# A change to a kernel

A Trainium2 kernel in Tile. Each change is traced through the code before it is run; then its result is given, and at the end why.

## The inputs

From the reference program:

~~~python
D_MODEL = 1024
BATCH = 1
SEQ = 4096
DEPTH = 1
HEAD_DIM = 64
ATTN_WIDTH = D_MODEL // 2
N_ATTN_HEADS = ATTN_WIDTH // HEAD_DIM
SG_WIDTH = D_MODEL // 2
SG_GROUP_DIM = 64
N_SG_GROUPS = SG_WIDTH // SG_GROUP_DIM
SG_CHUNK = 128
MEM_WIDTH = D_MODEL // 2
N_MEM_HEADS = 4
MEM_HEAD_DIM = MEM_WIDTH // N_MEM_HEADS
N_MEM = 256
D_MIX = ATTN_WIDTH + SG_WIDTH + MEM_WIDTH
IN_WIDTHS = (ATTN_WIDTH, ATTN_WIDTH, ATTN_WIDTH, ATTN_WIDTH,
             2 * SG_WIDTH, SG_WIDTH,
             MEM_WIDTH, MEM_WIDTH)
IN_WIDTH = sum(IN_WIDTHS)
DILATED_CONFIGS = ((128, 1), (512, 4), (2048, 16))
BAND_BLOCK = 64
N_REL_BUCKETS = 32
REL_MAX_DISTANCE = 1024
EPS = 1e-6
NEG_BIG = -1e30
kernel_name = "hybrid_dilated_sgu_memory_layer"
_first_inputs = setup_inputs
_narrow_inputs = setup_inputs
~~~

The reference program's inputs, by name, type and shape:

~~~text
x: float32 [1, 4096, 1024]
mem: float32 [1, 256, 1024]
norm_g: float32 [1, 1024]
mem_norm_g: float32 [1, 1024]
w_in: float32 [1, 1024, 4608]
sg_ln_g: float32 [1, 512]
sg_ln_b: float32 [1, 512]
sg_w: float32 [1, 8, 128, 128]
sg_b: float32 [1, 8, 128]
w_mem_kv: float32 [1, 1024, 1024]
w_out: float32 [1, 1536, 1024]
rel_bias: float32 [32, 8]
final_norm_g: float32 [1024]
~~~

## The kernel

This version passes the check below. Parts that the changes do not touch are left out, as marked.

~~~python
import math
from contextlib import ExitStack
import numpy as np
import concourse.bass as bass
import concourse.tile as tile
from concourse import mybir
from concourse.masks import make_identity
F32 = mybir.dt.float32
F32R = mybir.dt.float32r
AF = mybir.ActivationFunctionType
ALU = mybir.AluOpType
AX = mybir.AxisListType
PSUM = bass.MemoryType.PSUM
DRAM = bass.MemoryType.DRAM
S = 4096
D = 1024
KT = 8
P = 128
TT = 512
NT = S // TT
NR = 16
NI = 256
HI = 128
NH = 8
HD = 64
CFG = (1, 4, 16)
EPS = 1e-6
NEG = -1e30
RL = 384
def f(ap):
    return ap.bitcast(F32)
def sig(t, r4):
    return t.rearrange("p (u a b i) -> p a u i b", a=4, b=4, i=4)[:, r4]
def nat(t, r4):
    return t.rearrange("p (u i b a) -> p a u i b", a=4, b=4, i=4)[:, r4]
class Builder:
    def __init__(self, ctx, tc, a):
        self.ctx, self.tc, self.nc, self.a = ctx, tc, tc.nc, a
        nc = self.nc
        self.const = ctx.enter_context(tc.tile_pool(name="const", bufs=1))
        self.dram = ctx.enter_context(tc.tile_pool(name="dram", bufs=1, space=DRAM))
        c = self.const
        self.ident = c.tile([P, P], F32, name="ident")
        make_identity(nc, self.ident)
        self.mhalf = c.tile([P, 8], F32, name="mhalf")
        nc.gpsimd.memset(self.mhalf, -1.0)
        nc.scalar.activation(self.mhalf, self.mhalf, AF.Copy, scale=0.5)
        self.g_in = c.tile([P, KT], F32, name="g_in")
        nc.sync.dma_start(self.g_in, a["norm_gT"])
        self.g_q = c.tile([P, KT], F32, name="g_q")
        nc.vector.tensor_scalar_mul(self.g_q, self.g_in, HD ** -0.5)
        self.g_mem = c.tile([P, KT], F32, name="g_mem")
        nc.sync.dma_start(self.g_mem, a["mem_norm_gT"])
        self.rs_x = c.tile([P, S // P], F32, name="rs_x")
        self.rs_m = c.tile([P, 2], F32, name="rs_m")
        def dt(name, shape):
            t = self.dram.tile(shape, F32, name=name)
            setattr(self, name, t)
        dt("qH", [512, S])
        dt("qL", [512, S])
        dt("kH", [512, S])
        dt("kL", [512, S])
        dt("v1", [S, NH * 2 * HD])
        dt("v4", [S, NH * 2 * HD])
        dt("vF", [S, NH * HD])
        dt("rD", [1, S])
        dt("rM", [1, 256])
        dt("ysg", [S, 512])
        dt("ymT", [512, S])
        dt("GT", [512, S])
        dt("oH", [512, S])
        dt("oL", [512, S])
        dt("lD", [NH, S])
        dt("iD", [NH, S])
        dt("rowD", [3, NH, RL])
        dt("tabD", [NH, P, 3 * 256])
    def after(self, inst, prev):
        if prev is not None:
            self.tc.add_manual_dep(inst.ins, prev.ins.name, mybir.DependencyInfo(mybir.DependencyClass.NoSync, mybir.DependencyReason.DATA),
                                   reason="order")
    def rsqrt(self, out, ss, n, pool):
        nc = self.nc
        w = ss.shape[1]
        t = pool.tile([P, 8], F32, name="rsq_t", tag="rsq_t", bufs=2)
        nc.vector.tensor_scalar(t[:, :w], ss, 1.0 / n, EPS, ALU.mult, ALU.add)
        nc.gpsimd.tensor_tensor(out, t[:, :w], self.mhalf[:, :w], ALU.pow)
    def bias_tables(self, p, pp):
        nc, a = self.nc, self.a
        rb = p.tile([33, NH], F32, name="rb", bufs=1)
        nc.sync.dma_start(rb[:32], a["rel_bias"])
        nc.gpsimd.memset(rb[32:33], NEG)
        for c in range(3):
            oh = p.tile([33, RL], F32, name="oh", bufs=2)
            nc.sync.dma_start(oh, a["onehot"][:, c, :])
            yield
            ps = pp.tile([P, 512], F32, name="btps", tag="misc", bufs=1)
            nc.tensor.matmul(ps[:NH, :RL], rb, oh, start=True, stop=True)
            rows = p.tile([NH, RL], F32, name="rows", bufs=2)
# ... lines 99 to 101 left out
        for i in range(3 * NH + 2):
            yield
            if i < 3 * NH:
                c, h = divmod(i, NH)
                raws[i] = p.tile([P, 256], F32, name="btraw", bufs=3)
                src = self.rowD[c, h]
                nc.sync.dma_start(raws[i], bass.AP(src.tensor, src.offset, [[1, P], [1, 256]]))
            if i >= 2:
                c, h = divmod(i - 2, NH)
                nr = NR // CFG[c]
                tab = p.tile([P, 256], F32, name="bttab", bufs=2)
# ... lines 113 to 123 left out
    def load_w_kt(self, i, src, g, kt):
        nc = self.nc
        pool = self.px if i == 0 else self.pw
        raw = self.px.tile([P, 512], F32, name="raw", tag="raw", bufs=5)
        nc.sync.dma_start(raw, src[kt * P:(kt + 1) * P, :])
        h = pool.tile([P, 512], F32R, name="wh", tag="wh%d" % i, bufs=8)
        lo = pool.tile([P, 512], F32R, name="wl", tag="wl%d" % i, bufs=8)
        nc.scalar.activation(h, raw, AF.Copy, scale=g[:, kt:kt + 1])
        nc.vector.scalar_tensor_tensor(lo, raw, g[:, kt:kt + 1], f(h), ALU.mult, ALU.subtract)
        return h, lo
    def load_w(self, i, src, g):
        hl = [self.load_w_kt(i, src, g, kt) for kt in range(KT)]
        return [x[0] for x in hl], [x[1] for x in hl]
    def w_in(self, c):
        return self.a["w_in"][:, c:c + 512]
    def load_x_kt(self, src, kt, n=TT):
        nc = self.nc
        raw = self.px.tile([P, 512], F32, name="raw", tag="raw", bufs=5)
        nc.sync.dma_start(raw[:, :n], src[kt * P:(kt + 1) * P, :])
        h = self.px.tile([P, TT], F32R, name="xh", tag="xh", bufs=10)
        lo = self.px.tile([P, TT], F32R, name="xl", tag="xl", bufs=10)
        nc.scalar.copy(h[:, :n], raw[:, :n])
        nc.vector.tensor_sub(lo[:, :n], raw[:, :n], f(h[:, :n]))
        return h, lo
    def load_x(self, src, n=TT):
        hl = [self.load_x_kt(src, kt, n) for kt in range(KT)]
        return [x[0] for x in hl], [x[1] for x in hl]
    def mm3(self, out, pairs):
        nc = self.nc
        n = len(pairs)
        for i, ((lh, ll), (rh, rl)) in enumerate(pairs):
            nc.tensor.matmul(out, lh, rh, start=i == 0, stop=False)
            nc.tensor.matmul(out, lh, rl, start=False, stop=False)
            nc.tensor.matmul(out, ll, rh, start=False, stop=i == n - 1)
    def proj_T(self, ps, W, X, cb, n=TT):
        c = slice(cb * P, (cb + 1) * P)
        self.mm3(ps[:, :n], [((W[0][k][:, c], W[1][k][:, c]), (X[0][k][:, :n], X[1][k][:, :n])) for k in range(KT)])
    def proj_N(self, ps, W, X, st):
        c = slice(st * P, (st + 1) * P)
        self.mm3(ps, [((X[0][k][:, c], X[1][k][:, c]), (W[0][k], W[1][k])) for k in range(KT)])
    def split(self, pool, src, shape, tag, bufs, scale=None):
        nc = self.nc
        h = pool.tile(shape, F32R, name=tag + "h", tag=tag + "h", bufs=bufs)
        lo = pool.tile(shape, F32R, name=tag + "l", tag=tag + "l", bufs=bufs)
        nc.scalar.copy(h, src)
        nc.vector.tensor_sub(lo, src, f(h))
        return h, lo
    def proj_T_outer(self, pss, W, X, cbs, mid=None):
        for k in range(KT):
            for ps, cb in zip(pss, cbs):
                c = slice(cb * P, (cb + 1) * P)
                for i, (l, r) in enumerate(((W[0][k][:, c], X[0][k]), (W[0][k][:, c], X[1][k]), (W[1][k][:, c], X[0][k]))):
                    self.nc.tensor.matmul(ps, l, r, start=k == 0 and i == 0, stop=k == KT - 1 and i == 2,
                                          skip_group_check=True)
    def pass_a(self):
        nc, tc, a = self.nc, self.tc, self.a
        with tc.tile_pool(name="pa", bufs=2, reuse_waits="tile") as p, \
                tc.tile_pool(name="ppa", bufs=2, space=PSUM, reuse_waits="tile") as pp:
            def acc():
                return pp.tile([P, 512], F32, name="acc", tag="acc", bufs=7)
            def values(T, X, rs):
                for j in range(4):
                    ps = acc()
                    self.proj_N(ps, self.Wv, X, j)
                    t = p.tile([P, TT], F32, name="t")
                    nc.vector.tensor_scalar_mul(t, ps, rs[:, j:j + 1])
                    vt = p.tile([P, NH, 2, HD], F32R, name="vt")
                    tv = t.rearrange("p (h e) -> p h e", e=HD)
                    nc.scalar.copy(vt[:, :, 0, :], tv)
                    nc.vector.tensor_sub(vt[:, :, 1, :], tv, f(vt[:, :, 0, :]))
                    tok = slice(T * TT + j * P, T * TT + (j + 1) * P)
                    vv = f(vt).rearrange("p h s e -> p (h s e)")
                    nc.sync.dma_start(self.v1[tok, :], vv)
                    for u in range(2):
                        U = 8 * T + 2 * j + u
# ... lines 199 to 201 left out
                        nc.sync.dma_start(bass.AP(self.vF.tensor, self.vF.offset + U * 4 * 512,
                                                  [[NI * 512, 16], [512, 4], [1, 512]]), t[hp])
            def mem_rstd():
                ss = p.tile([P, 4], F32, name="ss")
                for j in range(2):
                    self.sumsq(p, ss, j, a["mem"][j * P:(j + 1) * P, :])
                self.rsqrt(self.rs_m, ss[:, :2], D, p)
            bt = self.bias_tables(p, pp)
            for T in range(NT):
# ... lines 211 to 215 left out
                else:
                    X = self.load_x(xs)
                ss = p.tile([P, 4], F32, name="ss")
# ... lines 219 to 227 left out
                rsb = self.bcast(p, pp.tile([P, 512], F32, name="pr", tag="misc", bufs=1), rs, 4)
# ... lines 229 to 232 left out
                rsn = p.tile([1, TT], F32, name="rsn")
# ... lines 234 to 239 left out
                for W, done, dh, dl in ((Wq, pq, self.qH, self.qL), (Wk, pk, self.kH, self.kL)):
                    for cb in range(4):
# ... lines 242 to 246 left out
                        t = p.tile([P, TT], F32, name="t")
# ... lines 248 to 262 left out
    def sumsq(self, p, ss, j, src):
        xn = p.tile([P, D], F32, name="xn")
        self.nc.sync.dma_start(xn, src)
        self.nc.scalar.activation(xn, xn, AF.Square, accum_out=ss[:, j:j + 1])
    def bcast(self, p, pr, rs, n):
        for j in range(n):
            self.nc.tensor.matmul(pr[:, j * P:(j + 1) * P], rs[:, j:j + 1].broadcast_to([P, P]), self.ident,
                                  start=True, stop=True)
        rsb = p.tile([P, TT], F32, name="rsb", bufs=2)
        self.nc.scalar.copy(rsb[:, :n * P], pr[:, :n * P])
        return rsb
    def pass_b(self):
        nc, tc, a = self.nc, self.tc, self.a
        w_in = a["w_in"]
        with tc.tile_pool(name="pb", bufs=1, reuse_waits="tile") as p, tc.tile_pool(name="ppb", bufs=2, space=PSUM, reuse_waits="tile") as pp:
            rsn = p.tile([P, S // P], F32, name="rsn")
            nc.sync.dma_start(rsn, self.rD.rearrange("a (c p) -> p (a c)", p=P), allow_slow_non_contiguous=True)
            raw = p.tile([P, 8, P], F32, name="sgraw", tag="u")
            nc.sync.dma_start(raw, a["sg_wT"])
            sw = self.split(p, raw, [P, 8, P], "sgw", 1)
            sgb = p.tile([P, 8], F32, name="sgb")
            nc.sync.dma_start(sgb, a["sg_bT"])
            lng = p.tile([P, 512], F32, name="lng")
            nc.sync.dma_start(lng, a["sg_ln_g"].broadcast_to([P, 512]))
            lnb = p.tile([P, 512], F32, name="lnb")
            nc.sync.dma_start(lnb, a["sg_ln_b"].broadcast_to([P, 512]))
            W = {0: self.Wvv}
            for T in range(NT):
                X = self.load_x(a["xT"][:, T * TT:(T + 1) * TT])
                vvh = p.tile([P, 4, 512], F32R, name="vvh")
                vvl = p.tile([P, 4, 512], F32R, name="vvl")
                u = p.tile([P, 4, 512], F32, name="u", tag="u")
                for j in range(4):
                    rs = rsn[:, 4 * T + j:4 * T + j + 1]
                    ps = pp.tile([P, 512], F32, name="acc", tag="acc", bufs=4)
                    self.proj_N(ps, W[0], X, j)
                    t = p.tile([P, 512], F32, name="t", tag="t1", bufs=3)
                    nc.scalar.activation(t, ps, AF.Gelu_apprx_tanh, scale=rs)
                    st = p.tile([P, 6], F32, name="st", bufs=2)
                    nc.vector.bn_stats(st, t)
                    mv = p.tile([P, 2], F32, name="mv", bufs=2)
                    nc.vector.bn_aggr(mv, st)
                    rv = p.tile([P, 1], F32, name="rv", bufs=2)
# ... lines 306 to 315 left out
                for j in range(4):
                    rs = rsn[:, 4 * T + j:4 * T + j + 1]
                    ps = pp.tile([P, 512], F32, name="acc", tag="acc", bufs=4)
                    self.proj_N(ps, W[1], X, j)
                    nc.scalar.activation(u[:, j, :], ps, AF.Gelu_apprx_tanh, scale=rs)
                for j in range(4):
                    rs = rsn[:, 4 * T + j:4 * T + j + 1]
                    ps = pp.tile([P, 512], F32, name="acc", tag="acc", bufs=4)
                    self.proj_N(ps, W[2], X, j)
                    t = p.tile([P, 512], F32, name="t", tag="t1", bufs=3)
                    nc.scalar.activation(t, ps, AF.Silu, scale=rs)
                    nc.vector.tensor_mul(u[:, j, :], u[:, j, :], t)
                for g in range(8):
                    if g % 2 == 0:
                        pm = pp.tile([P, 2, 256], F32, name="pm", bufs=2)
# ... lines 331 to 335 left out
    def pass_c(self, env):
        nc, tc, a = self.nc, self.tc, self.a
        sc = 128 ** -0.5
        with tc.tile_pool(name="pc", bufs=1, reuse_waits="tile") as p, \
                tc.tile_pool(name="ppc", bufs=2, space=PSUM, reuse_waits="tile") as pp:
            kmh = p.tile([P, 4, 256], F32R, name="kmh")
            kml = p.tile([P, 4, 256], F32R, name="kml")
            vmh = p.tile([P, 2, 512], F32R, name="vmh")
            vml = p.tile([P, 2, 512], F32R, name="vml")
            def block(W, X, cb, rsb):
                ps = pp.tile([P, 512], F32, name="acc", tag="acc", bufs=3)
                self.proj_T(ps, W, X, cb)
                t = p.tile([P, TT], F32, name="t", bufs=2)
                nc.vector.tensor_mul(t, ps, rsb)
                return t
            def scores(m, q):
                prs = []
                for s2 in range(2):
                    ps = pp.tile([P, 2, 256], F32, name="s", tag="s", bufs=2)
# ... lines 355 to 357 left out
                    mx = p.tile([P, 2], F32, name="mx", bufs=2)
                    nc.vector.tensor_reduce(mx, ps, AX.X, ALU.max)
                    nc.vector.tensor_scalar_mul(mx, mx, -sc)
                    pr = p.tile([P, 2, 256], F32, name="pr", bufs=3)
                    l = p.tile([P, 2], F32, name="l", bufs=2)
# ... lines 363 to 366 left out
                    for e in range(2):
                        nc.vector.tensor_scalar_mul(pr[:, e, :], pr[:, e, :], l[:, e:e + 1])
                    prs.append(pr)
                return prs
            def transposes(prs):
                pts = []
                for mt in range(2):
                    pt = pp.tile([P, 512], F32, name="pt", tag="pt", bufs=2)
                    for s in range(4):
                        nc.tensor.transpose(pt[:, s * P:(s + 1) * P], prs[s // 2][:, s % 2, mt * P:(mt + 1) * P], self.ident)
                    pts.append(self.split(p, pt, [P, 512], "pt", 2))
                return pts
            def values(m, pts, sil, ts_):
                rows = slice(m * P, (m + 1) * P)
                om = pp.tile([P, 512], F32, name="om", bufs=1)
                self.mm3(om, [((vmh[:, mt, rows], vml[:, mt, rows]), pts[mt]) for mt in range(2)])
                y = p.tile([P, TT], F32, name="y", bufs=2)
                nc.vector.tensor_mul(y, om, sil)
                nc.sync.dma_start(self.ymT[rows, ts_], y)
            def acc(m=0):
                return pp.tile([P, 512], F32, name="acc", tag="acc", bufs=3)
            X = self.load_x(a["memT"], 256)
# ... lines 389 to 398 left out
            W = self.load_w(0, a["w_kv"][:, 512:1024], self.g_mem)
            rsb = self.bcast(p, acc(), rs, 2)
            for m in range(4):
                t = p.tile([P, TT], F32, name="t", bufs=2)
# ... lines 403 to 405 left out
            for j in range(2):
                ps = acc()
                self.proj_N(ps, W, X, j)
                t = p.tile([P, TT], F32, name="t", bufs=2)
# ... lines 410 to 414 left out
            for T in range(NT):
                ts_ = slice(T * TT, (T + 1) * TT)
                X = self.load_x(a["xT"][:, ts_])
                rsb = p.tile([P, TT], F32, name="rsb", bufs=2)
                nc.sync.dma_start(rsb, self.rD[:, ts_].broadcast_to([P, TT]))
                for m in range(4):
# ... lines 421 to 425 left out
                    sil = p.tile([P, TT], F32, name="sil", bufs=3)
# ... lines 427 to 438 left out
    def pass_g(self, env):
        nc, a = self.nc, self.a
        X = self.load_x(a["xT"][:, :TT])
        for T in range(NT):
            ts_ = slice(T * TT, (T + 1) * TT)
            p, hl = None, []
            for m in range(4):
                if p is not env["p"]:
                    p = env["p"]
                    rsb = p.tile([P, TT], F32, name="rsb", bufs=2)
# ... lines 449 to 466 left out
                if T < NT - 1 and m >= 2:
                    for kt in ((0, 1), range(2, KT))[m - 2]:
                        hl.append(self.load_x_kt(a["xT"][:, (T + 1) * TT:(T + 2) * TT], kt))
                t = p.tile([P, TT], F32, name="t", bufs=env["t"])
                nc.vector.tensor_mul(t, ps, rsb)
# ... lines 472 to 474 left out
            X = [x[0] for x in hl], [x[1] for x in hl]
    def attention(self, gates, env, right):
        nc, tc, a = self.nc, self.tc, self.a
        LAG = 5
        units = [(h, half) for h in range(NH) for half in range(2)]
        with tc.tile_pool(name="te", bufs=1, reuse_waits="tile") as te, \
                tc.tile_pool(name="atp", bufs=2, space=PSUM, reuse_waits="tile") as pp, \
                tc.tile_pool(name="atd", bufs=2, space=DRAM) as pd, ExitStack() as late, ExitStack() as mid:
# ... lines 483 to 485 left out
            def groups(half):
                out = []
                for c, d in enumerate(CFG):
                    nr = NR // d
                    w = P // nr
                    for g in range(4):
                        blks = []
                        for jj in range(4):
# ... lines 494 to 497 left out
                            else:
                                cls, J = 4 * g + jj, half
                            nu = 2 * NI // w
                            u0, u1 = max(0, 2 * J - 1), min(nu, 2 * J + 3)
                            r0 = cls if c < 2 else g + 4 * jj
                            blks.append(dict(cls=cls, J=J, u0=u0, u1=u1, o=u0 - (2 * J - 1), n=64 * (u1 - u0),
                                             nA=64 * (2 * J + 1 - u0), nB=64 * (u1 - 2 * J - 1), r0=r0))
                        out.append(dict(c=c, d=d, nr=nr, w=w, g=g, blks=blks, cols=[(4 * g + jj, 16 + 4 * jj + g, 32 + 4 * jj + g)[c] for jj in range(4)]))
                return [out[4 * c + g] for g in range(4) for c in (0, 2, 1)]
            def alloc_unit(u):
                h, half = units[u]
                e = {}
                if half == 0:
                    p = (te, tl)[h % 2]
                    e["k"] = p.tile([P, S], F32R, name="k")
                    e["tab"] = p.tile([P, 3, 256], F32, name="tab")
                else:
                    e["k"], e["tab"] = st[u - 1]["k"], st[u - 1]["tab"]
                p = (te, tl)[u % 2]
                e["qhh"] = p.tile([P, S // 2], F32R, name="qhh")
                e["ql"] = p.tile([P, S // 2], F32R, name="ql")[:HD]
                e["mcol"] = te.tile([P, 48], F32, name="mcol", bufs=2)
# ... lines 520 to 522 left out
            def alloc_out(u):
                e = st[u]
                e["lcol"] = tl.tile([P, 48], F32, name="lcol", bufs=2)
                if u:
                    e["oacc"] = tl.tile([P, S // 2], F32, name="oacc", bufs=2)
                nc.gpsimd.memset(e["oacc"], 0.0)
            def load_unit(u):
                h, half = units[u]
                e = st[u]
                hs = slice(h * HD, (h + 1) * HD)
                qs = slice(half * 2048, (half + 1) * 2048)
                L = [(e["qhh"][:HD], self.qH[hs, qs]), (e["qhh"][HD:], self.qH[hs, qs]), (e["ql"], self.qL[hs, qs])]
                if half == 0:
                    for c in range(2):
                        cs = slice(c * 2048, (c + 1) * 2048)
                        L += [(e["k"][:HD, cs], self.kH[hs, cs]), (e["k"][HD:, cs], self.kL[hs, cs])]
                    L.append((e["tab"], self.tabD[h].rearrange("p (c k) -> p c k", c=3)))
                return [lambda o=o, i=i: nc.sync.dma_start(f(o) if o.dtype == F32R else o, i) for o, i in L]
            def stage1(u, gi, b2):
                e = st[u]
                half = units[u][1]
                G = e["groups"][gi]
                c, d, nr, w = G["c"], G["d"], G["nr"], G["w"]
                if b2 == 0:
                    n_ = max(B["n"] for B in G["blks"])
                    nb = (13 + LAG) // 3
                    e["ring"][gi] = te.tile([P, 4, n_], F32, name="ring", tag="ring%d" % n_, bufs=nb if n_ < 256 else 13 + LAG - nb)
                ring = e["ring"][gi]
                ps = pp.tile([P, 2, 256], F32, name="s", tag="s", bufs=3)
                for b1 in range(2):
                    B = G["blks"][2 * b2 + b1]
# ... lines 554 to 565 left out
                for b1 in range(2):
                    bi = 2 * b2 + b1
                    B = G["blks"][bi]
# ... lines 569 to 577 left out
            def dram4(dr):
                return bass.AP(dr.tensor, dr.offset, [[4, P], [512, 4], [1, 4]])
            def gather(e, col, tag, XQ):
                ps = pp.tile([P, 512], F32, name="x", tag="s" if tag == "m" else "pt", bufs=3)
                nc.tensor.transpose(ps[:16, :P], col[:, 0:16], self.ident)
                p = te if tag == "m" else tl
                rows = p.tile([16, P], F32, name="rows", tag=tag + "rows", bufs=2)
                nc.vector.tensor_copy(rows, ps[:16, :P])
                dr = pd.tile([2, 2048], F32, name=tag + "D", tag=tag + "D")
# ... lines 587 to 589 left out
                t2 = p.tile([P, 2, 16], F32, name="t2", tag=tag + "t2", bufs=2)
                XQ.dma_start(t2, dr.rearrange("c (i r) -> i c r", r=16))
                return t2
            def max_1(u):
                st[u]["t2"] = gather(st[u], st[u]["mcol"], "m", nc.sync)
            def max_2(u):
                e = st[u]
                t = te.tile([P, 16], F32, name="tx", bufs=2)
                self.after(nc.vector.tensor_max(t, e["mcol"][:, 32:48], e["t2"][:, 1, :]), self.last_dve)
                nc.vector.tensor_max(t, t, e["t2"][:, 0, :])
                negm = te.tile([P, 48], F32, name="negm", bufs=2)
                nc.vector.tensor_scalar_mul(negm[:, 32:48], t, -1.0)
                dr = pd.tile([2048], F32, name="nmD")
                XQ = nc.sync
                XQ.dma_start(dr.rearrange("(i r) -> i r", r=16), negm[:, 32:48])
                rows = te.tile([16, P], F32, name="nrows", bufs=2)
# ... lines 606 to 609 left out
            def max_3(u):
                e = st[u]
                ps = pp.tile([P, 512], F32, name="x", tag="s", bufs=3)
                self.after(nc.tensor.transpose(ps[:, :16], e["nrows"], self.ident[:16, :16]), self.last_pe)
                nc.vector.tensor_copy(e["negm"][:, 0:16], ps[:, :16])
            def load_v(u, gi):
                e = st[u]
                h, half = units[u]
                G = e["groups"][gi]
                d, nr, w, blks = G["d"], G["nr"], G["w"], G["blks"]
                if G["c"] < 2:
                    vt = te.tile([P, 5, P], F32R, name="vt", bufs=4)
# ... lines 622 to 624 left out
                    def ld(part, n, U, t, cnt):
                        if d == 4:
                            off = self.v4.offset + (blks[0]["cls"] * 1024 + U * 64) * 1024 + h * P
                            nc.sync.dma_start(f(vt[part:part + n, t:t + cnt, :]),
                                              bass.AP(self.v4.tensor, off, [[1024, n], [P * 1024, cnt], [1, P]]))
                        else:
                            off = self.v1.offset + U * 64 * 1024 + h * P
                            nc.sync.dma_start(f(vt[part:part + n, t:t + cnt, :]),
                                              bass.AP(self.v1.tensor, off, [[1024, n], [P * 1024, cnt], [1, P]]))
                    ld(0, P, U0 + 2 * t0, t0, t1 - t0)
                    if t0 == 1:
                        ld(0, 64, 0, 0, 1)
                    if t1 == 4:
                        ld(64, 64, U0 + 8, 4, 1)
                    e["v", gi] = vt
                else:
                    vz, hz = self.vz[self.nz], self.hz[self.nz]
                    self.nz = (self.nz + 1) % len(self.vz)
                    def src(i, n, j0):
                        return bass.AP(self.vF.tensor, self.vF.offset + ((4 * G["g"] + j0) * NI + i) * 512 + h * HD,
                                       [[512, n], [2 * NI * 512, 2], [1, HD]])
                    nc.sync.dma_start(vz[:, 1 + 2 * (1 - half)::4], src(64, P, 1 - half))
                    for k in range(2):
# ... lines 648 to 652 left out
            def exps(u, gi, b2):
                e = st[u]
                G = e["groups"][gi]
# ... lines 656 to 660 left out
                elif u + gi:
                    e["p", gi] = tm.tile([P, 4, 256], F32, name="p", bufs=3)
# ... lines 663 to 670 left out
            def transposes(u, gi, b2):
                e = st[u]
                half = units[u][1]
                G = e["groups"][gi]
# ... lines 675 to 678 left out
                def part(bi, which):
                    B = blks[bi]
                    if c < 2:
                        return pt_[:, bi, :P] if which == 0 else pt_[:, bi, B["n"] - P:B["n"]]
                    return pt_[:, 192 * bi + 64 * (bi % 2):192 * bi + 64 * (bi % 2) + P]
                if c < 2:
                    if b2 == 0:
                        ph = e.pop("ph", None) or tm.tile([P, 4, 2, P], F32R, name="ph", bufs=2)
                        e["pt", gi] = (ph, tm.tile([P, 4, 2, P], F32R, name="pl", bufs=2))
                    ph, pl = e["pt", gi]
                    pt = pp.tile([P, 4, P], F32, name="pt", bufs=3)
# ... lines 690 to 699 left out
                else:
                    if b2 == 0:
                        pf = tm.tile([P, 4, P], F32, name="pf", bufs=1)
                        pt = pp.tile([P, 4, P], F32, name="pt", bufs=3)
# ... lines 704 to 707 left out
                    else:
                        pq = tm.tile([P, 2, P], F32, name="pq", bufs=1)
                        pt = pp.tile([P, 4, P], F32, name="pt", bufs=3)
# ... lines 711 to 716 left out
            def pv(u, gi):
                e = st[u]
                G = e["groups"][gi]
                c, blks, g = G["c"], G["blks"], G["g"]
                o = pp.tile([P, 512], F32, name="o", bufs=2)
                if c < 2:
                    vt = e.pop(("v", gi))
                    phf, plf = [x.rearrange("p a b q -> p (a b q)") for x in e.pop(("pt", gi))]
                    for t in range(5):
# ... lines 726 to 732 left out
                        for x, src in enumerate((phf, plf)):
                            nc.tensor.matmul(o[:, o0:o1], vt[r0:r1, t, :], src[r0:r1, c0:c1], start=t == 0 and x == 0,
                                             stop=t == 4 and x == 1, skip_group_check=True)
                    dst = e["oacc"][:, 512 * g:512 * (g + 1)] if c == 0 else e["oacc"][:, g::4]
# ... lines 737 to 751 left out
            def finish(u):
                e = st.pop(u)
                h, half = units[u]
                XQ = nc.gpsimd if u < len(units) - 2 else nc.sync
                hs = slice(h * HD, (h + 1) * HD)
                for dst, rows in ((self.oH, slice(0, HD)), (self.oL, slice(HD, P))):
                    XQ.dma_start(dst[hs, half * 2048:(half + 1) * 2048], e["oacc"][rows])
                t2 = gather(e, e["lcol"], "l", XQ)
                t = tl.tile([P, 16], F32, name="tl", bufs=2)
                nc.gpsimd.tensor_add(t, e["lcol"][:, 32:48], t2[:, 1, :])
                nc.gpsimd.tensor_add(t, t, t2[:, 0, :])
                XQ.dma_start(self.lD[h, half * 2048:(half + 1) * 2048].rearrange("(i r) -> i r", r=16), t)
            n1 = 12 * len(units)
            pend = []
            def next_unit(u):
                alloc_unit(u)
                pend.extend(load_unit(u))
            def step1(a1, b2):
                u, gi = divmod(a1, 12)
                if gi == 4 and b2 == 0 and 0 < u < len(units) - 1:
                    next_unit(u + 1)
                if pend:
                    pend.pop(0)()
                stage1(u, gi, b2)
                if gi == 11 and b2 == 1:
                    max_1(u)
            def slot(n, fill):
                if 0 <= n + 3 < n1:
                    load_v(*divmod(n + 3, 12))
                s1 = [(self.a1 + b2 // 2, b2 % 2) for b2 in range(4)]
                if self.a1 < n + 12 + LAG and n not in (1, 4):
                    s1 = s1[:2], s1[2:]
                else:
                    s1 = s1[:1], s1[1:2]
                for b2 in range(2):
                    if 0 <= n < n1:
                        transposes(*divmod(n, 12), b2)
                    m2, m3 = n + LAG - 1, n + 1
                    if b2 == 1 and 12 <= m2 < n1 and m2 % 12 == 0:
                        max_2(m2 // 12)
                    if b2 == 0 and 12 <= m3 < n1 and m3 % 12 == 0:
                        max_3(m3 // 12)
                    for a1, b in s1[b2]:
                        if a1 < n1:
                            step1(a1, b)
                            self.a1 = a1 + b
                    if 0 <= n + 1 < n1:
                        exps(*divmod(n + 1, 12), b2)
                    fill()
                if 0 <= n - 1 < n1:
                    u, gi = divmod(n - 1, 12)
                    pv(u, gi)
                    if gi == 11:
                        finish(u)
            ET = mybir.EngineType
            with tc.manual_schedule(engines={ET.PE, ET.Activation, ET.DVE}):
                with tc.tile_pool(name="pg", bufs=2, reuse_waits="tile") as pg:
                    env["p"], env["t"] = pg, 3
                    env["acc"] = lambda m: pp.tile([P, 512], F32, name="acc", tag="pt", bufs=3) if m < 3 else \
                        pp.tile([P, 512], F32, name="acc", tag="o", bufs=2)
                    done = 0
                    for i, _ in enumerate(gates):
                        if i == 3:
                            alloc_unit(0)
                            pend.extend(load_unit(0))
                        if 3 <= i < 8 and pend:
                            pend.pop(0)()
                            if pend:
                                pend.pop(0)()
                        while done < 24 and done < (i - 8) * 2:
                            step1(*divmod(done, 2))
                            done += 1
                        if i == 22:
                            max_2(0)
                        if i == 25:
                            max_3(0)
                        if i == 26:
                            right.close()
                            tl = late.enter_context(tc.tile_pool(name="tl", bufs=1, side="right", reuse_waits="tile"))
                            st[0]["oacc"] = tl.tile([P, S // 2], F32, name="oacc", bufs=2)
                            next_unit(1)
                            while pend:
                                pend.pop(0)()
                            load_v(0, 0)
            with tc.manual_schedule(engines={ET.PE, ET.Activation, ET.DVE}):
                self.a1 = 12
                tm = mid.enter_context(tc.tile_pool(name="tm", bufs=1, side="right", reuse_waits="tile"))
                self.nz = 0
                st[0]["ph"] = tm.tile([P, 4, 2, P], F32R, name="ph", bufs=2)
                st[0]["p", 0] = tm.tile([P, 4, 256], F32, name="p", bufs=3)
                self.vz = [tm.tile([P, 9, HD], F32, name="vz%d" % i) for i in range(2)]
                self.hz = [tm.tile([P, 2, P], F32, name="hz%d" % i) for i in range(2)]
                for t in self.vz + self.hz:
                    nc.gpsimd.memset(t, 0.0)
                load_v(0, 1)
                out = Output(self, te, tl, pp, late, mid)
                for n in range(-1, n1 + 2):
                    slot(n, out.fill)
                    out.beside(n - n1)
                out.run(a["out"])
LOAD_W = [-29, -28, -27, -26, -23, -22, -21, -20, -17, -16, -13, -12, -10, -9, -7, -6, -5, -4, -3, -1]
SPLIT_W = [-27, -26, -25, -24, -21, -20, -16, -14, -13, -11, -10, -8, -7, -5, -4, -2, -1, 0, 1]
class Output:
    def __init__(self, b, te, tl, pp, late, mid):
        self.b, self.nc, self.a = b, b.nc, b.a
        self.te, self.tl, self.pp, self.late, self.mid = te, tl, pp, late, mid
        self.W = [([None] * 12, [None] * 12) for _ in range(2)]
        self.filler = iter(())
        self.Y = [[None] * 2 for _ in range(3)]
    def weights(self, i):
        kt, cg = self.todo[i]
        raw = self.raw[i % 4]
        self.b.after(self.nc.sync.dma_start(raw, self.a["w_out"][kt * P:(kt + 1) * P, cg * 512:(cg + 1) * 512]), self.b.last_dve)
    def split_w(self, i, fast=False):
        nc = self.nc
        kt, cg = self.todo[i]
        h, lo = self.W[cg][0][kt], self.W[cg][1][kt] = next(self.place)
        raw = self.raw[i % 4]
        if fast:
            nc.scalar.copy(h, raw)
            nc.vector.tensor_sub(lo, raw, f(h))
        else:
            nc.gpsimd.tensor_copy(h, raw)
            nc.gpsimd.tensor_sub(lo, raw, f(h))
    def places(self):
        te = self.te
        def several(tag, n):
            t = te.tile([P, 2 * n, 512], F32R, name="w" + tag, tag=tag)
            for i in range(n):
                yield t[:, 2 * i], t[:, 2 * i + 1]
        yield from several("k", 4)
        yield from several("ql", 2)
        for _ in range(12):
            t = te.tile([P, 2, 512], F32R, name="wring", tag="ring256", bufs=12)
            yield t[:, 0], t[:, 1]
        for _ in range(3):
            yield [te.tile([P, 512], F32R, name="wr", tag="ring192", bufs=6) for _ in range(2)]
        yield [te.tile([P, 512], F32R, name="wv", tag="vt", bufs=4) for _ in range(2)]
        for i in range(2):
            t = self.p.tile([P, 2, 512], F32R, name="wp%d" % i)
            yield t[:, 0], t[:, 1]
    def beside(self, n):
        te, tl = self.te, self.tl
        if n < -29:
            return
        if n == -29:
            self.place = self.places()
            raw = te.tile([P, 4, 512], F32, name="raw", tag="qhh")
            self.raw = [raw[:, i] for i in range(4)]
            self.todo = [(kt, cg) for rg in (1, 2, 0) for cg in range(2) for kt in range(4 * rg, 4 * rg + 4)]
        if n in LOAD_W:
            self.weights(LOAD_W.index(n))
        if n in SPLIT_W:
            self.split_w(SPLIT_W.index(n))
        if n == -16:
            k = tl.tile([P, 2, 4, 512], F32R, name="sg", tag="k")
            self.sg = [k[:, i] for i in range(2)]
            self.mm = [tl.tile([P, 4, 512], F32R, name="mm" + t, tag=t) for t in ("qhh", "ql")]
            self.sgn = [p.tile([P, 512], F32, name="sgn", tag="tab") for p in (te, tl)]
            self.load_sg(0)
            ym = f(self.sg[1]).rearrange("p (i a) b -> p i (a b)", i=4)
            self.ym = [ym[:, i].rearrange("p (b t) -> p b t", t=NI) for i in range(2)]
            self.load_mm(0)
        if n == -14:
            self.prep_sg(0)
            self.load_sg(1)
            self.accs = [self.pp.tile([P, 512], F32, name="acc", tag="s", bufs=3) for _ in range(3)]
            self.filler = self.partial()
        if n == -12:
            self.prep_mm(0)
        if n == -10:
            self.load_l(0)
        if n == -7:
            self.inv_l(0)
        if n == -8:
            self.aa = [tl.tile([P, 4, 512], F32R, name="aa", tag="oacc", bufs=2)]
        if n == -6:
            self.att = []
            for i, t in enumerate((self.mm[1], self.sg[1])):
                t = f(t).rearrange("p j (b t) -> p j b t", t=NI)
                self.att.append([t[:, j] for j in range(4)])
                self.load_att(0, self.att[i], slice(2 * i, 2 * i + 2))
        if n == -4:
            sc = [te.tile([P, 2, NI], F32, name="sc", tag="ring192", bufs=6) for _ in range(2)]
            self.prep = [self.prep_att(0, self.att[i], slice(2 * i, 2 * i + 2), sc, self.nc.vector) for i in range(2)]
        for i in range(2):
            if n in (i - 4, i - 3):
                next(self.prep[i], None)
    def partial(self):
        for rg in (1, 2):
            for i in (0, 2, 1):
                yield from self.mms(self.accs[i], 0, i // 2, i % 2, (rg,))
    def fill(self):
        for _ in range(2):
            m = next(self.filler, None)
            if m:
                m()
    def inv_l(self, half):
        self.nc.vector.reciprocal(self.lt, self.lt)
        self.nc.sync.dma_start(self.half_l(self.b.iD, half), self.lt)
    def load_l(self, half):
        self.lt = self.tl.tile([P, P], F32, name="lt", bufs=1)
        self.nc.sync.dma_start(self.lt, self.half_l(self.b.lD, half))
    def half_l(self, t, half):
        return t.rearrange("h (a t) -> h a t", t=P)[:, 16 * half:16 * half + 16, :]
    def load_sg(self, r):
        ysr = self.b.ysg.rearrange("(r i) d -> r i d", r=NR)
        for hf in range(2):
            self.nc.sync.dma_start(self.sgn[hf], ysr[r, hf * P:(hf + 1) * P, :])
    def prep_sg(self, r):
        nc = self.nc
        t = self.sg[r % 2].rearrange("p (s a) (b t) -> p s (a b) t", s=2, t=NI)
        for c2 in range(2):
            ps = self.pp.tile([P, 2, NI], F32, name="tp", tag="pt", bufs=3)
            for c1 in range(2):
                for hf in range(2):
                    cb = 2 * c2 + c1
                    nc.tensor.transpose(ps[:, c1, hf * P:(hf + 1) * P], self.sgn[hf][:, cb * P:(cb + 1) * P], self.b.ident)
            h, lo = t[:, 0, 2 * c2:2 * c2 + 2], t[:, 1, 2 * c2:2 * c2 + 2]
            nc.scalar.copy(h, ps)
            nc.vector.tensor_sub(lo, ps, f(h))
        self.Y[1][r % 2] = t[:, 0], t[:, 1]
    def load_mm(self, r):
        for i in range(2):
            self.nc.sync.dma_start(self.ym[i], self.cols(self.b.ymT, r)[:, 2 * i:2 * i + 2])
    def cols(self, t, r):
        return t[:, r * NI:(r + 1) * NI].rearrange("(b p) t -> p b t", p=P)
    def prep_mm(self, r):
        t = self.mm[r % 2].rearrange("p (s a) (b t) -> p s (a b) t", s=2, t=NI)
        for i in range(2):
            h, lo = t[:, 0, 2 * i:2 * i + 2], t[:, 1, 2 * i:2 * i + 2]
            self.nc.scalar.copy(h, self.ym[i])
            self.nc.vector.tensor_sub(lo, self.ym[i], f(h))
        self.Y[2][r % 2] = t[:, 0], t[:, 1]
    def load_att(self, r, at, bs=slice(0, 4)):
        nc, b = self.nc, self.b
        oh, ol, gt, lv = at
        n = bs.stop - bs.start
        for e in range(2):
            src = bass.AP(b.iD.tensor, b.iD.offset + (2 * bs.start + e) * S + r * NI, [[0, HD], [2 * S, n], [1, NI]])
            nc.sync.dma_start(lv[e * HD:(e + 1) * HD], src)
        for t, src in ((gt, b.GT), (oh, b.oH), (ol, b.oL)):
            nc.sync.dma_start(t, self.cols(src, r)[:, bs])
    def prep_att(self, r, at, bs=slice(0, 4), sc=None, nc_mul=None):
        nc = self.nc
        oh, ol, gt, lv = at
        g, o = sc or (gt, oh)
        (nc_mul or nc.gpsimd).tensor_mul(g, gt, lv)
        nc.vector.tensor_add(o, oh, ol)
        nc.vector.tensor_mul(o, o, g)
        yield
        t = self.aa[r % 2].rearrange("p (s a) (b t) -> p s (a b) t", s=2, t=NI)
        nc.scalar.copy(t[:, 0, bs], o)
        nc.vector.tensor_sub(t[:, 1, bs], o, f(t[:, 0, bs]))
        self.Y[0][r % 2] = t[:, 0], t[:, 1]
    def mms(self, ps, r, hf, cg, rgs):
        nc = self.nc
        ts_ = slice(hf * P, (hf + 1) * P)
        wh, wl = self.W[cg]
        for rg in rgs:
            yh, yl = self.Y[rg][r % 2]
            for k in range(4):
                kt = 4 * rg + k
                for i, (l, w) in enumerate(((yh, wh), (yh, wl), (yl, wh))):
                    yield lambda l=l[:, k, ts_], w=w[kt], a=rg == 1 and k + i == 0, o=rg == 0 and k == 3 and i == 2: \
                        nc.tensor.matmul(ps, l, w, start=a, stop=o, skip_group_check=True)
    def load_xt(self, r, hf):
        self.xt[hf] = self.p.tile([P, D], F32, name="xt", bufs=2)
        self.nc.sync.dma_start(self.xt[hf], self.a["x"].rearrange("(r i) d -> r i d", r=NR)[r, hf * P:(hf + 1) * P, :])
    def resid(self, ps, hf, cg):
        x = self.xt[hf][:, cg * 512:(cg + 1) * 512]
        self.nc.vector.tensor_add(x, ps, x)
        if cg == 0:
            self.ss[hf] = self.p.tile([P, 2], F32, name="ss", bufs=2)
        junk = self.pp.tile([P, 512], F32, name="junk", tag="o", bufs=2)
        self.nc.scalar.activation(junk, x, AF.Square, accum_out=self.ss[hf][:, cg:cg + 1])
    def norm(self, out, r, hf):
        nc, p, xt = self.nc, self.p, self.xt[hf]
        ss = p.tile([P, 1], F32, name="st", bufs=2)
        nc.vector.tensor_add(ss, self.ss[hf][:, 0:1], self.ss[hf][:, 1:2])
        rs = p.tile([P, 1], F32, name="rs", bufs=2)
        self.b.rsqrt(rs, ss, D, p)
        nc.vector.scalar_tensor_tensor(xt, xt, rs, self.fg, ALU.mult, ALU.mult)
        nc.sync.dma_start(out.rearrange("(r i) d -> r i d", r=NR)[r, hf * P:(hf + 1) * P, :], xt)
        if r < NR - 1:
            self.load_xt(r + 1, hf)
    def run(self, out):
        nc, te, tl = self.nc, self.te, self.tl
        self.mid.close()
        self.p = self.late.enter_context(self.b.tc.tile_pool(name="p3", bufs=1, side="right", reuse_waits="tile"))
        for i in range(20, 23):
            self.weights(i)
        self.split_w(19, True)
        self.weights(23)
        self.aa.append(tl.tile([P, 4, 512], F32R, name="aa", tag="oacc", bufs=2))
        self.ym = [te.tile([P, 2, NI], F32, name="ym", tag="vt", bufs=4) for _ in range(2)]
        self.fg = self.p.tile([P, D], F32, name="fg")
        nc.sync.dma_start(self.fg, self.a["final_g"].broadcast_to([P, D]))
        self.xt, self.ss = [None, None], [None, None]
        for hf in range(2):
            self.load_xt(0, hf)
        for m in self.filler:
            m()
        self.load_mm(1)
        for i in range(20, 24):
            self.split_w(i, True)
        def att():
            return [self.p.tile([P, 4, NI], F32, name=n) for n in ("oh", "ol", "gt", "lv")]
        at = att()
        self.load_att(1, at)
        for r in range(NR):
            for i in range(4):
                hf, cg = divmod(i, 2)
                if r == 0 and i < 3:
                    ps, rgs = self.accs[i], (0,)
                else:
                    ps, rgs = self.pp.tile([P, 512], F32, name="acc", tag="s", bufs=3), (1, 2, 0)
                for m in self.mms(ps, r, hf, cg, rgs):
                    m()
                self.resid(ps, hf, cg)
                if i == 0 and r < NR - 1:
                    self.prep_sg(r + 1)
                    self.prep_mm(r + 1)
                    if r < NR - 2:
                        self.load_sg(r + 2)
                        self.load_mm(r + 2)
                    if r == 2:
                        self.load_l(1)
                        self.inv_l(1)
                if i == 1:
                    self.norm(out, r, 0)
                    if r < NR - 1:
                        for _ in self.prep_att(r + 1, at):
                            pass
                        if r < NR - 2:
                            at = att()
                            self.load_att(r + 2, at)
            self.norm(out, r, 1)
def build(tc, a, phases="ABCT3", dump=None):
    with ExitStack() as ctx:
        b = Builder(ctx, tc, a)
        with ExitStack() as right:
            b.px = right.enter_context(tc.tile_pool(name="px", bufs=2, side="right", reuse_waits="tile"))
            env = {}
            with tc.tile_pool(name="pw", bufs=2, reuse_waits="tile") as b.pw:
                b.pass_a()
                b.pass_b()
                gates = b.pass_g(env)
                for _ in b.pass_c(env):
                    next(gates)
            b.attention(gates, env, right)
        if dump:
            for k, v in dump.items():
                tc.nc.sync.dma_start(v, getattr(b, k))
def t5_bucket(rel):
    half = 16
    max_exact = half // 2
    ret = (rel > 0).astype(np.int32) * half
    n = np.abs(rel)
    large = max_exact + (np.log(np.maximum(n, 1).astype(np.float32) / max_exact)
                         / math.log(1024 / max_exact) * (half - max_exact)).astype(np.int32)
    large = np.minimum(large, half - 1)
    return (ret + np.where(n < max_exact, n, large)).astype(np.int32)
def onehot():
    o = np.zeros((33, 3, RL), np.float32)
    for c, d in enumerate(CFG):
        rel = 191 - np.arange(RL)
        ok = np.abs(rel) <= 64
        bk = np.where(ok, t5_bucket(rel * d), 32)
        o[bk, c, np.arange(RL)] = 1.0
    return o
def arrange(inputs):
    i = {k: np.asarray(v) for k, v in inputs.items()}
    x = np.ascontiguousarray(i["x"][0])
    xT = np.ascontiguousarray(x.T)
    return {
        "x": x,
        "xT": xT,
        "x_s": np.ascontiguousarray(x.reshape(64, 4, 4, 4, D).transpose(0, 3, 2, 1, 4).reshape(S, D)),
        "xT_s": np.ascontiguousarray(xT.reshape(D, 64, 4, 4, 4).transpose(0, 1, 4, 3, 2).reshape(D, S)),
        "mem": np.ascontiguousarray(i["mem"][0]),
        "memT": np.ascontiguousarray(i["mem"][0].T),
        "norm_gT": np.ascontiguousarray(i["norm_g"][0].reshape(KT, P).T),
        "mem_norm_gT": np.ascontiguousarray(i["mem_norm_g"][0].reshape(KT, P).T),
        "w_in": np.ascontiguousarray(i["w_in"][0]),
        "sg_ln_g": np.ascontiguousarray(i["sg_ln_g"]),
# ... lines 1138 to 1146 left out
_OUT_SHAPE = (S, D)
def kernel(**inputs):
# ... lines 1149 to 1153 left out
    for name, arr in arrs.items():
        arrays[f"in_{name}"] = arr
        a[name] = nc.dram_tensor(f"in_{name}", arr.shape, mybir.dt.from_np(arr.dtype), kind="ExternalInput").ap()
    a["out"] = nc.dram_tensor("out_y", _OUT_SHAPE, F32, kind="ExternalOutput").ap()
# ... lines 1158 to 1162 left out
~~~

## The check

Each version is built for the chip and then run in the instruction-level simulator with its race detector on. The run must end, and the outputs must be finite and agree with the reference within bounds. A version can fail by a data race, a semaphore race, a deadlock, NaN or inf, wrong values, a read of memory that it has not written, or a refusal by the build. The simulator fills memory that was never written with NaN and refuses most reads of bytes that still belong to an earlier tile. Tile gives a tile its slot at its first write; tiles of one tag take their slots in the order in which the code first writes them, while other ready work may be reordered; a deadlock over slots is found when the kernel is built.

## Change 1, to the kernel above

~~~diff
--- before.py
+++ after.py
@@ -849,7 +849,7 @@
                     slot(n, out.fill)
                     out.beside(n - n1)
                 out.run(a["out"])
-LOAD_W = [-29, -28, -27, -26, -23, -22, -21, -20, -17, -16, -13, -12, -10, -9, -7, -6, -5, -4, -3, -1]
+LOAD_W = [-29, -28, -27, -26, -23, -22, -21, -20, -17, -16, -13, -12, -10, -9, -7, -6, -5, -4, -3, -1, 0, 1, -1, 0]
 SPLIT_W = [-27, -26, -25, -24, -21, -20, -16, -14, -13, -11, -10, -8, -7, -5, -4, -2, -1, 0, 1]
 class Output:
     def __init__(self, b, te, tl, pp, late, mid):
@@ -860,13 +860,15 @@
         self.Y = [[None] * 2 for _ in range(3)]
     def weights(self, i):
         kt, cg = self.todo[i]
-        raw = self.raw[i % 4]
+        if i >= 22:
+            self.raw.append(self.te.tile([P, 512], F32, name="raw", tag="vt", bufs=4))
+        raw = self.raw[i]
         self.b.after(self.nc.sync.dma_start(raw, self.a["w_out"][kt * P:(kt + 1) * P, cg * 512:(cg + 1) * 512]), self.b.last_dve)
     def split_w(self, i, fast=False):
         nc = self.nc
         kt, cg = self.todo[i]
         h, lo = self.W[cg][0][kt], self.W[cg][1][kt] = next(self.place)
-        raw = self.raw[i % 4]
+        raw = self.raw[i]
         if fast:
             nc.scalar.copy(h, raw)
             nc.vector.tensor_sub(lo, raw, f(h))
@@ -897,10 +899,11 @@
         if n == -29:
             self.place = self.places()
             raw = te.tile([P, 4, 512], F32, name="raw", tag="qhh")
-            self.raw = [raw[:, i] for i in range(4)]
+            self.raw = [raw[:, i % 4] for i in range(22)]
             self.todo = [(kt, cg) for rg in (1, 2, 0) for cg in range(2) for kt in range(4 * rg, 4 * rg + 4)]
-        if n in LOAD_W:
-            self.weights(LOAD_W.index(n))
+        for i in range(24):
+            if LOAD_W[i] == n:
+                self.weights(i)
         if n in SPLIT_W:
             self.split_w(SPLIT_W.index(n))
         if n == -16:
@@ -1039,12 +1042,8 @@
         nc, te, tl = self.nc, self.te, self.tl
         self.mid.close()
         self.p = self.late.enter_context(self.b.tc.tile_pool(name="p3", bufs=1, side="right", reuse_waits="tile"))
-        for i in range(20, 23):
-            self.weights(i)
         self.split_w(19, True)
-        self.weights(23)
         self.aa.append(tl.tile([P, 4, 512], F32R, name="aa", tag="oacc", bufs=2))
-        self.ym = [te.tile([P, 2, NI], F32, name="ym", tag="vt", bufs=4) for _ in range(2)]
         self.fg = self.p.tile([P, D], F32, name="fg")
         nc.sync.dma_start(self.fg, self.a["final_g"].broadcast_to([P, D]))
         self.xt, self.ss = [None, None], [None, None]
@@ -1052,9 +1051,10 @@
             self.load_xt(0, hf)
         for m in self.filler:
             m()
-        self.load_mm(1)
         for i in range(20, 24):
             self.split_w(i, True)
+        self.ym = [te.tile([P, 2, NI], F32, name="ym", tag="vt", bufs=4) for _ in range(2)]
+        self.load_mm(1)
         def att():
             return [self.p.tile([P, 4, NI], F32, name=n) for n in ("oh", "ol", "gt", "lv")]
         at = att()
~~~

### Trace

1. Hunks in order.
 - `LOAD_W` grows from 20 to 24 entries, adding n = 0, 1, -1, 0 for weights 20 to 23.
 - `weights` allocates a new `te` tile of tag `vt` (bufs=4) for i >= 22, appends it to `self.raw`, and indexes `self.raw[i]`.
 - `split_w` indexes `self.raw[i]`.
 - `beside` makes a list of 22 views of the `qhh`-tag tile and replaces the `in`/`index` test with a loop over 24.
 - `run` loses four `weights` calls. The `ym` tiles (tag `vt`) and `load_mm(1)` move behind splits 20 to 23.

2. The duplicate entries in `LOAD_W`. `LOAD_W[i] == n` is tested for each i, so duplicates are not lost as they would be with `index`. At n=-29 only i=0 fires, after `self.raw` and `self.todo` are made. A middle trip, n=-10, fires i=12. At n=-1, i=19 then i=22 fire; at n=0, i=20 then i=23; at n=1, i=21. The driver runs `for n in range(-1, n1 + 2)` with n1 = 12*16 = 192, so `beside` is called with -193 to 1. The value 1 is reached, and all 24 loads are issued once.

3. Does the append land at the right index? The list has length 22 at n=-29. `weights(22)` at n=-1 appends index 22, and `weights(23)` at n=0 appends index 23. Indices 20 and 21 are already views, so loading 21 after 23 does no harm. The comprehension reads the local `raw` with i % 4 in 0..3. Every index matches.

4. Is a raw quarter overwritten before its split has read it? The order inside `beside` is loads, then split.
 - Load 20 uses quarter 0, last held by weight 16. `SPLIT_W[16]` is -1 and the load is at 0, so the read is written first.
 - Load 21 uses quarter 1, held by weight 17. `SPLIT_W[17]` is 0 and the load is at 1.
 - Load 19 at -1 uses quarter 3, held by weight 15, split at -2.
 - Load 18 at -3 follows split 14 at -4.
 - Weight 18 is split at 1 from quarter 2, and weight 19 in `run` from quarter 3. Nothing now overwrites these, because 22 and 23 no longer use quarters 2 and 3.

 Each load follows in program order the Pool read it must respect. Tile tracks that WAR dependency and supplies the semaphore, so the `NoSync` edge of `after` is not what protects the bytes.

5. Which `vt` slots do the new tiles take? The group list runs c in (0, 2, 1), so gi % 3 == 1 is c=2 and has no `vt`. The last four `vt` tiles are those of a1 = 186, 188, 189 and 191. `load_v` for 191 is called in slot(188), before the -1 call. Its first write therefore precedes that of raw 22. Lines 622 to 624 are left out, but the call `vt = te.tile([P, 5, P]...)` and its writes are printed.

6. Is anything live in the slot that raw 22 takes? `pv` is called with n - 1 in slot n. `pv(186)` is in slot(187), and the -1 call follows slot(191), so the oldest slot's reader is already written. Raw 23 at n=0 follows slot(192), and its slot was 188's, read in slot(189). Tile 191 is read by `pv` in slot(192) and is not displaced by either raw. The DMA into a reused slot waits for the PE readers through the slot release.

7. The next users of `vt` are the `wv` pair from `places`. Its yields count 4 (k), 2 (ql), 12 (ring256), 3 (ring192), 1 (vt) and 2 (wp), so weight i=21 gets `wv`. It is first written in `run` by `nc.scalar.copy(h, raw)`, then by the subtraction. First-write order is 186, 188, 189, 191, raw22, raw23, wv h, wv lo, ym0, ym1. The `wv` tiles need the slots of 189 and 191, whose reads are done by slot(192). They stay live to the end as weights.

8. Could this form a slot deadlock? `ym` needs two more slots, and only raw22 and raw23 can supply them. Their last readers are `split_w(22, True)` and `split_w(23, True)`, on Activation and DVE. The `ym` lines now stand after the loop over 20 to 24, so those readers precede the `ym` writes in the code. Splits 22 and 23 write `wp0` and `wp1` in `self.p`, opened earlier in `run`, and need no `vt` slot. The cycle that the old `ym` placement would have made is absent: no instruction ahead of the splits waits for `ym`.

9. Do the moved loads block the SP queue in a circle? Load 20 waits for Pool's split 16, which needs raw 16 (loaded at -5) and a `ring256` slot. Load 21 waits for split 17, with raw 17 from -4. `finish(15)` uses `nc.sync`, but its DMAs in slot(192) are written before the n=0 loads. None of these producers waits for a later SP load. `self.b.last_dve` is a DVE instruction already traced, so its edge points backwards. Its assignment is in omitted lines, but `weights` already read that name at n=-29.

10. Does the later `ym` leave a reader with old bytes? Until `run` rebinds it, `self.ym` names views of `sg[1]`; `load_mm(0)` and `prep_mm(0)` use it at -16 and -12. Between the old and new places only `load_xt`, the filler matmuls and the splits run, and none reads `ym`. The first new reader is `prep_mm(1)` in r=0, i=0, after `load_mm(1)` has filled both [P,2,256] tiles from blocks `2*i:2*i+2`. `load_mm(2)` comes after that read.

11. The filler was suspected of needing a weight that is now late. `partial` covers rg 1 and 2 for accs 0, 2 and 1. `todo` puts rg 1 and 2 in i=0..15, all split by -2. Rg 0 weights are i=16..23, first used in the r loop after all the splits. Weight reads by kt are through `self.W[cg]`, filled by then.

12. Legality and space. Raw 22 is [P,512] fp32, 2048 bytes, in a slot sized to [P,5,P], 2560 bytes, so nothing grows. The destination is SBUF and the DMA is a plain copy with no cast, so issue from `nc.sync` fits the Trainium skill's DMA page, which ties casts and accumulates to GpSimd. The fast splits read the SBUF tile on ScalarE and VectorE with F32R outputs, the same operand kinds as `load_w_kt`. All operands start at partition 0, so the two-input quadrant hazard does not arise.

13. Weighing. No certain fault was found. The riskiest access is the DMA of raw 22 into a `vt` slot at n=-1, while attention is still draining. It is closed by `pv(u, gi)` in slot(187) having read that slot, with tile 191 kept in another of the four. The second risk, `ym` behind the raws, is closed by its place after the split loop. The forecast is a pass, with some doubt left for scheduler behaviour in the unseen parts.

Verdict before the run: it passes the check (chance of passing: 90 in 100).

### Result

The version passed the check.

## Why change 1 passed

A near version deadlocked:

~~~text
DeadlockException: Deadlock detected!
Tile wv_24815 (needed by I-24817, InstTensorCopy from kernel.py::873) is waiting for a slot of tag 'vt' of pool 'te' (bufs=4); all of that tag's slots are held by raw_24729, raw_24766, ym_24789, ym_24790.
Tile xt_24895 (needed by I-24896, InstDMACopy from kernel.py::1023) is waiting for a slot of tag 'xt' (without tag= or offset=, a tile's tag is its name) of pool 'p3' (bufs=2); all of that tag's slots are held by xt_24793, xt_24795.
Tile gt_24904 (needed by I-24908, InstDMACopy from kernel.py::997) is waiting for a slot of tag 'gt' (without tag= or offset=, a tile's tag is its name) of pool 'p3' (bufs=1); all of that tag's slots are held by gt_24827.
[cut]
~~~

From that version to this one:

~~~diff
--- before.py
+++ after.py
@@ -1045,5 +1045,4 @@
         self.split_w(19, True)
         self.aa.append(tl.tile([P, 4, 512], F32R, name="aa", tag="oacc", bufs=2))
-        self.ym = [te.tile([P, 2, NI], F32, name="ym", tag="vt", bufs=4) for _ in range(2)]
         self.fg = self.p.tile([P, D], F32, name="fg")
         nc.sync.dma_start(self.fg, self.a["final_g"].broadcast_to([P, D]))
@@ -1053,7 +1052,8 @@
         for m in self.filler:
             m()
-        self.load_mm(1)
         for i in range(20, 24):
             self.split_w(i, True)
+        self.ym = [te.tile([P, 2, NI], F32, name="ym", tag="vt", bufs=4) for _ in range(2)]
+        self.load_mm(1)
         def att():
             return [self.p.tile([P, 4, NI], F32, name=n) for n in ("oh", "ol", "gt", "lv")]
~~~

Tag `vt` has `bufs=4`. At the tail its tiles are first written in this order: those of groups 186, 188, 189, 191, then raw 22, raw 23, the two `wv` tiles, and the two `ym` tiles. The raws take the slots of 186 and 188. The `wv` tiles of weight 21 take those of 189 and 191, whose last `pv` reads are written in slot(190) and slot(192). `ym` must then have the raws' slots, and `split_w(22, True)` and `split_w(23, True)` are the raws' last readers. This works because `self.ym = [...]` and `self.load_mm(1)` stand after `for i in range(20, 24)`.

In the near version `load_mm(1)` wrote `ym` before those splits, so `ym` took the slots of 189 and 191. The message lists the holders as `raw_24729, raw_24766, ym_24789, ym_24790`, with `wv_24815` waiting. The `wv` tile belongs to split 21, which precedes splits 22 and 23 on the manually scheduled Activation and DVE. The raws therefore could not be freed, and `ym` is used in the later r loop. The waits on `xt` and `gt` are likely consequences.

The deciding rule is slot assignment at first write, in code order within a tag. It comes from the stated check, and the message's holder list agrees with it. In the kernel before the change no raw used `vt`, so two `ym` and two `wv` tiles filled the four slots.

The trace in hindsight. The forecast was right. Steps 7 and 8 decided it: they list the first-write order and find that only the raws can give `ym` its slots, after splits 22 and 23. Step 10 is false in "only `load_xt`, the filler matmuls and the splits run": `nc.sync.dma_start(self.fg, ...)` also stands between the two places. It does not touch `ym`, so the conclusion holds. The load and split schedule, the yields 4, 2, 12, 3, 1, 2 and the 2048 and 2560 bytes recount correctly. Step 9 leaned on the left-out assignment of `last_dve`, and step 5 on partly printed `load_v`. The pass settles both doubts for the build and the simulator only; a chip run is not run.

To carry over. When staging tiles are moved into a tag that other long-lived tiles share, list all first writes of that tag in code order and check that each new tile's slot is freed by a reader written before it. A long-lived tile written ahead of the staging tiles' last readers can take the slots that an earlier reader in the same engine order needs.
